# A change to a kernel

A Trainium2 kernel in raw Bass. Each change is traced through the code before it is run; then its result is given, and at the end why.

## The inputs

From the reference program:

~~~python
D_MODEL = 1024
BATCH = 1
SEQ = 512
DEPTH = 2
D_MIX = D_MODEL
GROUP = D_MIX // 4
HEAD_DIM = 64
N_HEADS = GROUP // HEAD_DIM
D_IN = 10 * GROUP
CONV_WIDTH = 31
RET_CHUNK = 128
RET_ROT_THETA = 10000.0
MOBA_BLOCK = 256
MOBA_TOPK = 3
MOBA_QCHUNK = 64
ROPE_THETA = 500000.0
ROT_DIM = HEAD_DIM // 4
POOL_WINDOWS = (2, 4, 8, 16)
POOL_GROUP = GROUP // len(POOL_WINDOWS)
D_FF = -(-8 * D_MODEL // (3 * 256)) * 256
NEG = -1e30
kernel_name = "hybrid_parallel_conv_ret_moba_pool"
_drawn_inputs = setup_inputs
def setup_inputs(seed: int = 0) -> dict:
    key = jax.random.key(seed)
    ks = jax.random.split(key, 24)
    f32 = jnp.float32
    nrm = lambda k, shp, sc: jax.random.normal(k, shp, f32) * sc
    L = DEPTH
    return {
        "x": nrm(ks[0], (BATCH, SEQ, D_MODEL), 1.0),
        "attn_pre_g": 1.0 + nrm(ks[1], (L, D_MODEL), 0.05),
        "w_in": nrm(ks[2], (L, D_MODEL, D_IN), D_MODEL ** -0.5),
        "conv_w": nrm(ks[3], (L, CONV_WIDTH, GROUP), CONV_WIDTH ** -0.5),
        "conv_b": nrm(ks[4], (L, GROUP), 0.02),
        "conv_ln_g": 1.0 + nrm(ks[5], (L, GROUP), 0.05),
        "conv_ln_b": nrm(ks[6], (L, GROUP), 0.02),
        "ret_gn_g": 1.0 + nrm(ks[7], (L, GROUP), 0.05),
        "ret_gn_b": nrm(ks[8], (L, GROUP), 0.02),
        "pool_w": nrm(ks[9], (L, len(POOL_WINDOWS), POOL_GROUP, POOL_GROUP), POOL_GROUP ** -0.5),
        "pool_b": nrm(ks[10], (L, GROUP), 0.02),
        "pool_scale": 1.0 + nrm(ks[11], (L, GROUP), 0.1),
        "w_out": nrm(ks[12], (L, D_MIX, D_MODEL), D_MIX ** -0.5),
        "attn_post_g": 1.0 + nrm(ks[13], (L, D_MODEL), 0.05),
        "ffn_pre_g": 1.0 + nrm(ks[14], (L, D_MODEL), 0.05),
        "w_gate": nrm(ks[15], (L, D_MODEL, D_FF), D_MODEL ** -0.5),
        "w_up": nrm(ks[16], (L, D_MODEL, D_FF), D_MODEL ** -0.5),
        "w_down": nrm(ks[17], (L, D_FF, D_MODEL), D_FF ** -0.5),
        "ffn_post_g": 1.0 + nrm(ks[18], (L, D_MODEL), 0.05),
    }
def setup_inputs(seed=0):
    import zlib
    import numpy as np
    out = dict(_drawn_inputs(seed))
    spreads = {}
    factors = {'conv_ln_b': 4.734, 'ret_gn_b': 5.349, 'pool_b': 2.938}
    for name, (base, spread) in spreads.items():
        noise = np.random.default_rng([zlib.crc32(name.encode()), seed]).standard_normal(out[name].shape)
        drawn = base * np.exp(spread * noise) if base else spread * noise
        out[name] = __import__('jax').numpy.asarray(drawn.astype(out[name].dtype))
    for name, factor in factors.items():
        out[name] = (out[name] * factor).astype(out[name].dtype)
    return out
~~~

## The kernel

This version passes the check below. Parts that the changes do not touch are left out, as marked.

~~~python
import math
from contextlib import ExitStack
import concourse.bass as bass
from concourse import mybir
F32 = mybir.dt.float32
F16 = mybir.dt.float16
BF16 = mybir.dt.bfloat16
I32 = mybir.dt.int32
ALU = mybir.AluOpType
ACT = mybir.ActivationFunctionType
AX_X = mybir.AxisListType.X
P = 128
DM = 1024
S = 512
L = 2
KT = DM // P
HALF = S // 2
NT = S // P
G = DM // 4
# ... lines 20 to 22 left out
FF = 2816
FT = FF // P
WINDOWS = (2, 4, 8, 16)
SLOT = 2048
PARTS = 4
# ... lines 28 to 41 left out
N_IN, N_OUT, N_GU, N_DN = 10, 4, FT, FT // 2
OUT0 = N_IN
GU0 = OUT0 + N_OUT
DN0 = GU0 + N_GU
SLOTS = DN0 + N_DN
GU_HEAD = 4
FAST = tuple(range(GU_HEAD + 1, FT))
DN_FAST = tuple(range(2, 10))
PLAIN = tuple(p for p in range(N_DN) if p not in DN_FAST)
# ... lines 51 to 56 left out
UNITS = []
# ... lines 58 to 63 left out
TAIL0 = 2 * len(DN_FAST) + 1
# ... lines 65 to 78 left out
NU = len(UNITS)
UNIT_AT = {(slot, t): i for i, (slot, tiles) in enumerate(UNITS) for t in tiles}
FIRST_OF = {slot: min(i for i in range(NU) if UNITS[i][0] == slot) for slot in range(SLOTS)}
# ... lines 82 to 90 left out
PAIR = (0, 2, 6, 4)
# ... lines 92 to 106 left out
    l, slot = n // SLOTS, n % SLOTS
# ... lines 108 to 137 left out
FREED_BY, REST = {}, []
# ... lines 139 to 148 left out
for i, (slot, tiles) in enumerate(UNITS):
# ... lines 150 to 157 left out
GU_TICK = TICK0[FIRST_OF[GU0]]
AT = [
    {
        ("pre_T", 2): 57, ("pre_T", 3): 58, ("moba_T", 0): 96, ("moba_T", 1): 107, ("moba_stage", 0): 124,
        ("moba_stage", 1): 134, ("moba_T", 2): 150, ("moba_stage", 2): 158, ("moba_stage", 3): 164,
        ("moba_stage", 4): 174, ("moba_stage", 5): 176, ("moba_Y", 0): 179, ("moba_T", 3): 180,
        ("moba_stage", 6): 184, ("conv_T", 0): 186, ("moba_stage", 7): 208, ("ret_T", 0): 211,
        ("conv_Y", 0): 211, ("ret_S", 0): 212, ("ret_O", 0): 217, ("ret_T", 1): 219, ("moba_stage", 8): 221,
        ("ret_S", 1): 225, ("ret_O", 1): 229, ("moba_stage", 9): 258, ("ret_T", 2): 277,
        ("moba_stage", 10): 280, ("ret_S", 2): 280, ("moba_stage", 11): 285, ("moba_Y", 1): 293,
        ("ret_Y", 0): 299, ("ret_T", 3): 302, ("pool_Y", 0): 304, ("ret_O", 2): 304, ("ret_S", 3): 307,
        ("ret_O", 3): 310, ("conv_T", 1): 315, ("conv_Y", 1): 327, ("ret_Y", 1): 343, ("pool_Y", 1): 350,
        ("fpre_T", 0): 372, ("fpre_T", 1): 374, ("fpre_T", 2): 415, ("fpre_T", 3): 438, ("pre_T", 0): TICKS - 12,
# ... lines 171 to 177 stand in the diff
        ("conv_Y", 0): 204, ("ret_S", 0): 205, ("ret_O", 0): 211, ("ret_T", 1): 212, ("moba_stage", 8): 218,
        ("ret_S", 1): 223, ("ret_O", 1): 227, ("moba_stage", 9): 254, ("ret_T", 2): 273, ("ret_S", 2): 277,
        ("moba_stage", 10): 278, ("moba_stage", 11): 282, ("moba_Y", 1): 290, ("ret_Y", 0): 296,
        ("pool_Y", 0): 297, ("ret_T", 3): 297, ("ret_O", 2): 302, ("ret_S", 3): 305, ("ret_O", 3): 311,
# ... lines 182 to 187 left out
for name, cols in (("cw", 2 * CW), ("cb", 2),
# ... lines 189 to 195 left out
for name, _, cols, _ in PARX_FROM:
# ... lines 197 to 200 left out
for name, cols in (("ident", P), ("tri", P), ("ident16", P // 2),
                   ("neg16", P // 2), ("rqc", NT * NH * 32), ("rqs", NT * NH * 32),
                   ("rkc", NT * NH * 32), ("rks", NT * NH * 32), ("mc", NT * NH * 8), ("ms", NT * NH * 8),
                   ("adj", 2 * 16)):
    CST[name] = CST_COLS
    CST_COLS += cols
def trunk_program(nc, x, weights, params, gains, pool_w, consts, out):
    with ExitStack() as ctx:
        def sb(name, shape, dt=F32):
            return ctx.enter_context(nc.sbuf_tensor(name, shape, dt))
        def sem(name):
            return ctx.enter_context(nc.semaphore(name))
        xs = sb("xs", [P, NT, DM])
        hT = sb("hT", [P, 2, KT, S], F16)
        R = sb("R", [P, 2048])
        Z = sb("Z", [P, 2 * (HALF + 14) + 2 * (HALF + 12) + HALF + 8 + 2 * HALF])
# ... lines 217 to 223 left out
        E = sb("E", [P, 4672])
# ... lines 225 to 229 left out
        ps = ctx.enter_context(nc.psum_tensor("ps", [P, 8 * 512], F32))
        bank = [ps[:, 512 * i:512 * (i + 1)] for i in range(8)]
# ... lines 232 to 289 left out
        yq = [E[:, 0:DM], Z[:, 0:DM], R[:, 0:DM], R[:, DM:2 * DM]]
# ... lines 291 to 298 left out
        def half(s):
            return slice(HALF * s, HALF * (s + 1))
        def span(tiles):
            return slice(P * tiles[0], P * (tiles[-1] + 1))
        def tok(t):
            return slice(P * t, P * (t + 1))
# ... lines 305 to 312 left out
        def pair(t):
            return ps[:, 512 * PAIR[t]:512 * (PAIR[t] + 2)]
# ... lines 315 to 323 left out
        unit_done = sem("unit_done")
# ... lines 325 to 390 left out
        dn_half = sem("dn_half")
        s_sum = sem("s_sum")
        s_hi = sem("s_hi")
        s_lo = sem("s_lo")
        q11_sb = sem("q11_sb")
# ... lines 396 to 401 stand in the diff
        hS_lo = sem("hS_lo")
        x_sum = sem("x_sum")
        x2_in = [sem(f"x2_in{i}") for i in range(2)]
        x1_sum = [sem(f"x1_sum{i}") for i in range(2)]
# ... lines 406 to 420 left out
        def tile_no(l, slot, t):
            return l * NU + UNIT_AT[(slot, t)] + 1
# ... lines 423 to 455 left out
        def dn_blocks(n, j, p, b0, b1):
            at = 2 * RAW * AT_QUAD[n][0] + HALF_QUADS[n][0] * RAW * j + 7 * HALF * p
            return ring_all[:, at + HALF * b0:at + HALF * b1]
# ... lines 459 to 495 left out
        def raw_freed(n):
            slot, part = n // PARTS, n % PARTS
# ... lines 498 to 500 left out
        def _(sp):
            def gain_load(g, l):
                sp.dma_start(gbc[:, g % 2, :], gains[l, g, :, :]).then_inc(gain_in[g % 2], 16)
            sp.dma_start(xs[:, 0, :], x[tok(0), :]).then_inc(x_in[0], 16)
            gain_load(1, 0)
            sp.dma_start(ident, consts[:, 0:P]).then_inc(ident_in, 16)
            sp.dma_start(xs[:, 1, :], x[tok(1), :]).then_inc(x_in[1], 16)
            for n in range(PARTS * L * SLOTS):
# ... lines 509 to 522 left out
                if n == 2 * PARTS - 1:
                    for t in range(2, NT):
                        sp.dma_start(xs[:, t, :], x[tok(t), :]).then_inc(x_in[t], 16)
# ... lines 526 to 543 left out
            for i in range(2 * NT):
                t, cols = i // 2, slice(512 * (i % 2), 512 * (i % 2 + 1))
                sp.wait_ge(out_ready, i + 1)
                sp.dma_start(out[tok(t), cols], xs[:, t, cols]).then_inc(stored, 16)
# ... lines 548 to 550 left out
        def _(pool):
# ... lines 552 to 563 left out
                nc.gpsimd.tensor_tensor(pbs, pbs, par[:, l, PAR["ps"]:PAR["ps"] + 2],
                                        ALU.mult).then_inc(setup_done, 1)
            for i, n in enumerate(FAST_SLOTS):
# ... lines 567 to 569 left out
                nc.gpsimd.dma_start(raw[:, x1, :], weights[PARTS * n, :, :],
                                    accum_op=ALU.add).then_inc(x1_sum[i % 2], 16)
                pool.wait_ge(x2_in[i % 2], 16 * (i // 2 + 1))
                nc.gpsimd.dma_start(raw[:, x2, :], weights[PARTS * n + 2, :, :],
                                    accum_op=ALU.add).then_inc(x2_sum[i % 2], 16)
        @block.tensor
        def _(pe):
            mm = nc.tensor.matmul
# ... lines 578 to 596 left out
            def unit(l, i, between):
# ... lines 598 to 601 left out
                if FIRST_OF[slot] == i and slot < DN0 and not by_parts:
                    pe.wait_ge(lo_split, PARTS * (l * SLOTS + slot + 1))
# ... lines 604 to 609 left out
                pre = {0: "pre", GU0: "fpre"}.get(slot)
                if pre == "fpre":
                    pe.wait_ge(h_lo, xno(pre, l, tiles[-1]) + 1)
                if slot < OUT0:
                    b = unit_bank(slot, s)
                    take(b, *last_read(l, slot, s))
                    for c in range(2):
                        for k in range(KT):
                            if c or k:
                                between(KT * c + k)
                            if pre and k == 0:
                                pe.wait_ge(h_lo, xno(pre, l, tiles[c]) + 1)
                            if by_parts and c == 0 and k % 2 == 0:
                                pe.wait_ge(lo_split, k // 2 + 1)
                            if slot in TOKEN_MAJOR:
                                cols, rows = slice(0, G), tok(2 * s + c)
                            else:
                                cols, rows = slice(P * c, P * (c + 1)), half(s)
# ... lines 628 to 632 left out
                elif wide:
# ... lines 634 to 637 left out
                    for c in range(2):
                        for k in range(KT):
                            if c or k:
                                between(KT * c + k)
                            cols = slice(P * c, P * (c + 1))
# ... lines 643 to 645 left out
                elif slot < GU0:
# ... lines 647 to 652 left out
                    for i, (m, c) in enumerate([(0, 0), (1, 0), (0, 1), (1, 1)]):
# ... lines 654 to 656 left out
                        cols = slice(512 * m, 512 * (m + 1))
# ... lines 658 to 662 left out
                else:
                    for m, k in enumerate(WORK[i]):
                        last = dn_plain(l, k, t, m, between)
                        if (l, t, k) == (L - 1, NT - 1, len(ITEMS) - 1):
                            last.then_inc(dn_half, 1)
                last.then_inc(unit_done, 1)
            def seven_products(l, f, between):
# ... lines 670 to 678 left out
                def product(b, q, a, first, last):
                    for k in range(KT // 2):
                        cols = slice(P * k, P * (k + 1))
                        for j, (pw, pa) in enumerate(((0, 0), (0, 1), (1, 0))):
                            ins = mm(bank[b][:, 0:HALF], quad(n, q, pw)[:, cols], a[pa][:, k, :],
                                     start=first and k == 0 and j == 0, stop=last and k == KT // 2 - 1 and j == 2,
                                     skip_group_check=True)
# ... lines 686 to 709 left out
            def dn_seven(l, k, between):
                g, p = ITEMS[k]
                n, j = l * SLOTS + DN0 + k // 2, k % 2
                first, last_ = p == DN_FAST[0], p == DN_FAST[-1]
# ... lines 714 to 725 left out
                products = (
# ... lines 727 to 731 left out
                    (2, a12, [PAIR[0] + 1, PAIR[1] + 1], y_free[0:2]),
                    (1, s4, [PAIR[0] + 1, PAIR[1] + 1], None))
                for i, (blk, a, banks, free) in enumerate(products):
                    if i:
                        between(i)
                    if first and free:
                        for b, f_ in zip(banks, free):
                            take(b, *f_)
                    for t in range(2):
                        if len(banks) == 1:
                            dst, fresh = bank[banks[0]][:, HALF * t:HALF * (t + 1)], t == 0
                        else:
                            dst, fresh = bank[banks[t]][:, half(int(blk == 1))], blk != 1
# ... lines 745 to 750 stand in the diff
                n, j = l * SLOTS + DN0 + k // 2, k % 2
                if t == (COVER_TILES[0] if k < TAIL0 else 0):
# ... lines 753 to 761 stand in the diff
                    f = 2 * p + c
                    pe.wait_ge(f_lo, fno(l, f, t))
                    for i, (pw, pa) in enumerate(((0, 0), (1, 0), (0, 1))):
                        ins = mm(bank[b][:, :], fT[:, pa, f, tok(t)], dn_quad(n, j, c, pw),
                                 start=fresh and c == 0 and i == 0, stop=c == 1 and i == 2, skip_group_check=True)
                return ins
            def h_T(kind, l, t):
                n = xno(kind, l, t)
                pe.wait_ge(xn_sb, n + 1)
                for b in (PAIR[t], PAIR[t] + 1):
                    if kind == "fpre":
# ... lines 773 to 843 left out
            def moba_T(l, t):
# ... lines 845 to 850 left out
            def moba_S(l, t, h0):
# ... lines 852 to 859 left out
                for h in (h0, h0 + 1):
                    b, r = (4, 6)[h % 2], rows_of(h)
                    mm(bank[b][:, 0:P * (t + 1)], mqT[r, t % 2, h // 2, :], mkT[r, h // 2, 0:P * (t + 1)], start=False,
                       stop=True, skip_group_check=True).then_inc(mS_ps, 1)
# ... lines 864 to 882 left out
            def moba_stage(l, s, k):
# ... lines 884 to 925 left out
            h_T("pre", 0, 1)
            for l in range(L):
                for i in range(NU):
                    unit(l, i, lambda part: small_products(l, TICK0[i] + part))
        @block.scalar
        def _(act):
            A = nc.scalar.activation
            def copy(dst, src, scale=1.0):
                return A(dst, src, ACT.Copy, scale=scale)
            def square_y(kind, l, t):
                if l < 0:
                    return
# ... lines 938 to 945 stand in the diff
                  accum_out=ssq[:, t:t + 1]).then_inc(y_sq, 1)
            def square_x(kind, l, t):
                if l == L:
                    return
                if kind == "pre" and l == 0:
                    act.wait_ge(x_in[t], 16)
                else:
                    act.wait_ge(x_upd, yno(*(("post", l) if kind == "fpre" else ("fpost", l - 1)), t) + 1)
                A(pair(t), xs[:, t, :], ACT.Square, scale=DM ** -0.5,
                  accum_out=ssq[:, 4 + t:5 + t]).then_inc(x_sq, 1)
            def h_hi_of(kind, l, t):
                if l == L:
                    return
                act.wait_ge(hT_ps, xno(kind, l, t) + 1)
                copy(hT[:, 0, :, tok(t)], pair(t).rearrange("p (k t) -> p k t", k=KT),
                     A_SCALE / RN).then_inc(h_hi, 1)
            def hi_of(src, ready, kt, l, s, scale, done):
                act.wait_ge(ready, hs(l, s) * (2 if ready is pool_y32 else 1))
                copy(ycat[:, 0, kt:kt + 2, half(s)], src, scale).then_inc(done, 1)
# ... lines 965 to 973 left out
            def glu_tanh(l, s):
                act.wait_ge(unit_done, unit_no(l, CONV_G, s))
                th_free((hb_sb, hs(l, s)))
                A(th, b256(unit_bank(CONV_G, s)), ACT.Tanh, scale=0.5 * UNSCALE).then_inc(glu_th, 1)
            def rg_tanh(l, s):
                act.wait_ge(unit_done, unit_no(l, RG, s))
# ... lines 980 to 1016 left out
            def from_unit(l, slot, s, dst, done):
                act.wait_ge(unit_done, unit_no(l, slot, s))
                copy(dst, b256(unit_bank(slot, s)), UNSCALE).then_inc(done, 1)
            def ret_T_copy(l, t):
# ... lines 1021 to 1023 left out
                copy(rT, b128(4)).then_inc(retT_sb, 1)
            def ret_O_copy(l, t):
# ... lines 1026 to 1028 left out
                copy(osb[:, t % 2, :], bank[5][:, 0:G]).then_inc(retO_sb, 1)
            def moba_in(l, s, q):
                slot, done = ((MQ, mq_sb), (MK, mk_sb))[q]
                act.wait_ge(unit_done, unit_no(l, slot, s))
# ... lines 1033 to 1036 left out
            def m_T_copy(l, t):
# ... lines 1038 to 1042 left out
                copy(mqT[:, t % 2, :, :], b128(4)[:, 0:2, :]).then_inc(mqT_sb, 1)
                copy(mkT[:, :, tok(t)], b128(4)[:, 2:4, :]).then_inc(mkT_sb, 1)
# ... lines 1045 to 1055 left out
            def m_PT_copy(l, t, h):
# ... lines 1057 to 1060 left out
                copy(pT[:, h % 2, 0:t + 1, :], b128(5)[:, 0:t + 1, :]).then_inc(mPT_sb, 1)
# ... lines 1062 to 1071 left out
            def silu(l, f, tiles):
                n = fno(l, f, tiles[0])
                act.wait_ge(unit_done, tile_no(l, GU0 + f, tiles[0]))
# ... lines 1075 to 1078 left out
            def hidden_hi(l, f, tiles):
                n = fno(l, f, tiles[0])
                act.wait_ge(f_sb, n)
                copy(fT[:, 0, f, f_cols(f, tiles)], fbuf[:, n % 2, 0:f_width(f, tiles)]).then_inc(f_hi, 1)
            def fS_hi(l, p):
# ... lines 1084 to 1089 stand in the diff
                    act.wait_ge(y0_sb, NT * (l + 1))
                for t in range(2):
                    copy(yq[t][:, 512:512 + HALF], bank[PAIR[0]][:, half(t)]).then_inc(q11_sb, 1)
            def h32_copy(l, t):
                act.wait_ge(h_lo, xno("fpre", l, t) + 1)
                copy(h32_by_tile[:, t // 2, :, P * (t % 2):P * (t % 2 + 1)],
                     pair(t).rearrange("p (k t) -> p k t", k=KT), A_SCALE / RN).then_inc(h32_in, 1)
            def hS_hi_of(l, c):
                act.wait_ge(h_sum, 4 * l + HS_SUM[c])
                copy(hS[c][:, 0], h32[:, HS_AT[c][0], HS_AT[c][1]], HS_SIGN[c]).then_inc(hS_hi, 1)
            def p1_copy(l, f):
                i = fast_no(l, f)
                act.wait_ge(p1_ps, i)
                copy(bank[gu_bank(f) + 1][:, 0:HALF], bank[gu_bank(f)][:, 0:HALF]).then_inc(p1_copied, 1)
            def u_copy(l, f):
# ... lines 1105 to 1108 left out
                copy(u_w, bank[gu_bank(f) + 1][:, 0:HALF]).then_inc(u_sb, 1)
            def v_copy(l, f):
# ... lines 1111 to 1114 left out
                copy(v_w, bank[gu_bank(f) + 1][:, 0:HALF]).then_inc(v_sb, 1)
            def head_steps(l, i0, i1):
                for i in range(i0, i1):
# ... lines 1118 to 1120 left out
                    split_hi(*FREED_BY[l * NU + FIRST_OF[GU0] + i])
            def main_steps(l, i0, i1):
                for i in range(i0, i1):
                    f, _ = HIDDEN[i]
                    new = FREED_BY[l * NU + FIRST_OF[GU0] + i - 1] if i > i0 else []
                    if i > i0:
                        silu(l, *HIDDEN[i - 1])
                    split_hi_chunks(new, 0, 1)
                    if f in FAST:
# ... lines 1130 to 1149 stand in the diff
                if n >= L * SLOTS:
                    return
                if FREE_AFTER[n] and part == 0:
                    act.wait_ge(unit_done, FREE_AFTER[n])
                i = PARTS * n + part
                if n % SLOTS >= DN0:
                    j, c = part // 2, part % 2
                    if not seven(n, j):
                        src, landed, value = raw_home(i)
                        act.wait_ge(landed, value)
                        copy(dn_quad(n, j, c, 0), src, W_SCALE).then_inc(hi_split, 1)
                    elif c == 0:
# ... lines 1162 to 1164 left out
                        copy(dn_blocks(n, j, 0, 0, 3), dn_raw(n, j)[1], W_SCALE).then_inc(hi_split, 1)
                    else:
                        act.wait_ge(x_sum, SUMS0[n] + 3 * sum(seven(n, e) for e in range(j + 1)))
                        copy(dn_blocks(n, j, 0, 3, 7), dn_sum(j), W_SCALE).then_inc(hi_split, 1)
                elif not fast(n):
                    src, landed, value = raw_home(i)
                    act.wait_ge(landed, value)
                    copy(quad(n, part, 0), src, W_SCALE).then_inc(hi_split, 1)
                elif part == 0:
                    src, landed, value = raw_home(i)
                    act.wait_ge(landed, value)
                    copy(quad(n, Q_A11, 0), src, W_SCALE).then_inc(hi_split, 1)
                elif part == 1:
# ... lines 1178 to 1180 left out
                    copy(quads2(n, Q_B22, 0), raw_pair(i + 1), W_SCALE).then_inc(hi_split, 1)
                else:
# ... lines 1183 to 1187 left out
                    copy(quads2(n, Q_X1 if part == 2 else Q_X3, 0),
                         x12_pair(n) if part == 2 else raw[:, NRAW + 2:NRAW + 4, :], W_SCALE).then_inc(hi_split, 1)
            def split_hi(*slots):
                for n in slots:
                    for part in range(PARTS):
                        split_hi_chunk(n, part)
            def split_hi_chunks(slots, c0, c1):
                k = PARTS * len(slots)
                for c in range(k * c0 // 4, k * c1 // 4):
                    split_hi_chunk(slots[c // PARTS], c % PARTS)
            square_x("pre", 0, 0)
            square_x("pre", 0, 1)
            split_hi(0)
            h_hi_of("pre", 0, 0)
            h_hi_of("pre", 0, 1)
            split_hi(1, 2)
            act.wait_ge(setup_done, SCALED + L)
            split_hi(3)
# ... lines 1206 to 1220 stand in the diff
                split_hi(z + 6)
                glu_tanh(l, 0)
                split_hi(z + 7)
                m_T_copy(l, 0)
                moba_in(l, 1, 0)
                split_hi(z + 8)
# ... lines 1227 to 1301 left out
                h_hi_of("fpre", l, 3)
# ... lines 1303 to 1309 left out
                for n in REST[l]:
                    if sums_due < 2 and FREE_AFTER[n] > l * NU + LAST_SEVEN[sums_due]:
                        q11_copy(l, sums_due)
                        sums_due += 1
# ... lines 1314 to 1328 stand in the diff
                  accum_out=ssq[:, NT - 1 + 4 * m:NT + 4 * m]).then_inc(y_sq, 1)
        @block.vector
        def _(dve):
            V = nc.vector
# ... lines 1333 to 1339 left out
            def rsqrt(cols, fill=None):
                xx, tt, yy = rsx[:, cols], rst[:, cols], rsy[:, cols]
# ... lines 1342 to 1365 left out
            def weight_sums(n, step):
# ... lines 1367 to 1371 left out
                if step == 0:
                    dve.wait_ge(lo_split, base)
                    dve.wait_ge(x1_sum[i % 2], 16 * (i // 2 + 1))
                    V.tensor_tensor(raw[:, NRAW + 2, :], raw[:, r + 1, :], raw[:, r + 2, :], ALU.add).then_inc(x_sum, 1)
                else:
                    dve.wait_ge(x_sum, done + 1)
                    V.tensor_tensor(raw[:, NRAW + 3, :], raw[:, NRAW + 2, :], raw[:, r + 3, :],
                                    ALU.add).then_inc(x_sum, 1)
            def dn_weight_sums(n, j):
                at = SUMS0[n] + 3 * (j and seven(n, 0))
                for e in range(2):
                    _, landed, value = raw_home(PARTS * n + 2 * j + e)
                    dve.wait_ge(landed, value)
                dve.wait_ge(lo_split, PARTS * n + 2 * j)
                (b12, _, b22, b21), three = dn_raw(n, j)
                x = [dn_sum(j)[:, HALF * c:HALF * (c + 1)] for c in range(4)]
                V.tensor_tensor(dn_sum(j)[:, 0:2 * HALF].rearrange("p (c t) -> p c t", c=2),
                                three[:, 0:2 * HALF].rearrange("p (c t) -> p c t", c=2),
                                b12.unsqueeze(1).to_broadcast([P, 2, HALF]), ALU.add).then_inc(x_sum, 1)
                dve.wait_ge(x_sum, at + 1)
                V.tensor_tensor(x[2], x[0], b22, ALU.add).then_inc(x_sum, 1)
                dve.wait_ge(x_sum, at + 2)
                V.tensor_tensor(x[3], x[2], b21, ALU.add).then_inc(x_sum, 1)
            def split_lo_part(slot, part):
                if slot >= L * SLOTS:
                    return
# ... lines 1398 to 1403 stand in the diff
                    weight_sums(slot, 1)
                dve.wait_ge(hi_split, n + 1)
                if slot % SLOTS >= DN0:
                    j, c = part // 2, part % 2
                    if not seven(slot, j):
                        src, at = raw_home(n)[0], [dn_quad(slot, j, c, p) for p in range(2)]
                    elif c == 0:
                        src, at = dn_raw(slot, j)[1], [dn_blocks(slot, j, p, 0, 3) for p in range(2)]
                    else:
                        src, at = dn_sum(j), [dn_blocks(slot, j, p, 3, 7) for p in range(2)]
                elif not fast(slot):
                    src, at = raw_home(n)[0], [quad(slot, part, p) for p in range(2)]
                elif part == 0:
                    src, at = raw_home(n)[0], [quad(slot, Q_A11, p) for p in range(2)]
                elif part == 1:
                    src, at = raw_pair(n + 1), [quads2(slot, Q_B22, p) for p in range(2)]
                else:
                    src = x12_pair(slot) if part == 2 else raw[:, NRAW + 2:NRAW + 4, :]
                    at = [quads2(slot, Q_X1 if part == 2 else Q_X3, p) for p in range(2)]
                V.scalar_tensor_tensor(out=at[1], in0=src, scalar=W_SCALE, in1=at[0], op0=ALU.mult,
                                       op1=ALU.subtract).then_inc(lo_split, 1)
            def split_lo(*slots):
                for slot in slots:
                    for part in range(PARTS):
                        split_lo_part(slot, part)
            def split_lo_chunks(slots, c0, c1):
                k = PARTS * len(slots)
                for c in range(k * c0 // 4, k * c1 // 4):
                    split_lo_part(slots[c // PARTS], c % PARTS)
            def h_sums(l):
# ... lines 1434 to 1439 left out
                V.tensor_tensor(h32[:, 0, 0], h32[:, 0, 0], h32[:, 1, 1], ALU.add).then_inc(h_sum, 1)
# ... lines 1441 to 1446 left out
            def c12_add(l, f):
                b = gu_bank(f)
                dve.wait_ge(u_sb, fast_no(l, f))
                V.tensor_tensor(bank[b + 2][:, 0:HALF], bank[b + 3][:, 0:HALF], u_w, ALU.add).then_inc(c12_ps, 1)
            def c22_add(l, f):
                b = gu_bank(f)
                dve.wait_ge(v_sb, fast_no(l, f))
                V.tensor_tensor(bank[b + 3][:, 0:HALF], bank[b + 3][:, 0:HALF], v_w, ALU.add).then_inc(c22_ps, 1)
            def rstd(c, mean_done, other=None):
# ... lines 1456 to 1459 left out
                else:
                    tick(V.tensor_scalar(v, ssq[:, c:c + 1], ssq[:, other:other + 1], 1e-6, ALU.add, ALU.add))
                after()
                tick(V.tensor_scalar(y.bitcast(I32), v.bitcast(I32), -0.5, RSQRT_MAGIC, ALU.mult, ALU.add))
# ... lines 1464 to 1466 left out
                tick(V.scalar_tensor_tensor(out=h, in0=h, scalar=-10.0 / 3.0, in1=h, op0=ALU.add, op1=ALU.mult))
                after()
                tick(V.scalar_tensor_tensor(out=y, in0=h, scalar=5.0, in1=y, op0=ALU.add, op1=ALU.mult))
                after()
                tick(V.tensor_scalar(h, y, y, v, ALU.mult, ALU.mult))
                after()
# ... lines 1473 to 1479 stand in the diff
                    norm_out(t)
# ... lines 1481 to 1486 stand in the diff
                                            op1=ALU.mult))
                after()
                V.scalar_tensor_tensor(out=xs[:, t, :], in0=pair(t), scalar=UNSCALE / RN, in1=xs[:, t, :],
                                       op0=ALU.mult, op1=ALU.add).then_inc(x_upd, 1)
            def norm_out(t):
                n = yno("fpost", L - 1, t)
# ... lines 1493 to 1496 left out
                for m in range(2):
                    cols = slice(512 * m, 512 * (m + 1))
                    src = bank[PAIR[t] + m][:, :]
# ... lines 1500 to 1502 left out
                    V.scalar_tensor_tensor(out=xs[:, t, cols], in0=src, scalar=UNSCALE / RN, in1=xs[:, t, cols],
                                           op0=ALU.mult, op1=ALU.add).then_inc(out_ready, 1)
            def norm_x(kind, l, t):
                if l == L:
                    return
                n = xno(kind, l, t)
                r = rstd(4 + t, (x_sq, n + 1))
                if t == 0:
                    dve.wait_ge(gain_in[1], 16 * (2 * l + (1 if kind == "pre" else 2)))
                if n > 1:
                    dve.wait_ge(hT_ps, n - 1)
                if kind == "fpre" and t == 1:
                    dve.wait_ge(convT_ps, hs(l, 1))
                    dve.wait_ge(mY_ps, hs(l, 1))
                V.scalar_tensor_tensor(out=xn[t % 2], in0=xs[:, t, :], scalar=r, in1=gbc[:, 1, :], op0=ALU.mult,
                                       op1=ALU.mult).then_inc(xn_sb, 1)
            def h_lo_of(kind, l, t):
                if l == L:
                    return
                dve.wait_ge(h_hi, xno(kind, l, t) + 1)
                V.scalar_tensor_tensor(out=hT[:, 1, :, tok(t)], in0=pair(t).rearrange("p (k t) -> p k t", k=KT),
                                       scalar=A_SCALE / RN, in1=hT[:, 0, :, tok(t)], op0=ALU.mult,
                                       op1=ALU.subtract).then_inc(h_lo, 1)
# ... lines 1526 to 1530 left out
            def glu(l, s):
                dve.wait_ge(unit_done, unit_no(l, CONV_A, s))
# ... lines 1533 to 1539 left out
            def conv(l, s, n):
                if (l, s) not in taps_done:
# ... lines 1542 to 1545 left out
                    if s == 0:
                        dve.wait_ge(hT_ps, xno("pre", l, NT - 1) + 1)
# ... lines 1548 to 1603 left out
            def ret_rotate(l, s, q):
                slot = (RQ, RK)[q]
                dve.wait_ge(unit_done, unit_no(l, slot, s))
# ... lines 1607 to 1613 left out
            def moba_rotate(l, s):
                dve.wait_ge(mq_sb, hs(l, s))
                dve.wait_ge(mk_sb, hs(l, s))
                if s == 0:
                    dve.wait_ge(hT_ps, xno("pre", l, NT - 2) + 1)
                    dve.wait_ge(consts_in, 16)
                for q in range(2):
                    u = mqk[:, q, :, :].rearrange("p t (a d) -> p (t a) d", d=HD)[:, :, 0:16].rearrange(
                        "p a (h d) -> p a h d", h=2)
                    ins = rotate(u, u, table("mc", s, 8), table("ms", s, 8), 2 * NH, 8)
                    if q == 0:
                        scratch_read[:] = [(dve_tick, tick(ins))]
                    else:
                        ins.then_inc(mrot, 1)
                        scratch_read[:] = [(mrot, hs(l, s))]
# ... lines 1629 to 1742 left out
            def hidden_lo(l, f, tiles):
                n, w = fno(l, f, tiles[0]), P * len(tiles)
                dve.wait_ge(f_hi, n)
                cols, w = f_cols(f, tiles), f_width(f, tiles)
                V.tensor_tensor(fT[:, 1, f, cols], fbuf[:, n % 2, 0:w], fT[:, 0, f, cols],
                                ALU.subtract).then_inc(f_lo, 1)
            def fS_sums(l, p):
# ... lines 1750 to 1762 left out
                V.tensor_tensor(f_sum[:, 3 * HALF:4 * HALF], f_sum[:, 2 * HALF:3 * HALF], f_all[:, 0:HALF],
                                ALU.add).then_inc(s_sum, 1)
# ... lines 1765 to 1770 left out
            def q_sums(l, g):
                i = 6 * (2 * l + g)
                dve.wait_ge(unit_done, l * NU + LAST_SEVEN[g] + 1)
# ... lines 1774 to 1777 left out
                for t in range(2):
                    V.tensor_tensor(yq[2 + t][:, 512 + HALF:DM], p6[:, half(t)], yq[t][:, 512:512 + HALF],
                                    ALU.add).then_inc(q_sb, 1)
                dve.wait_ge(q_sb, i + 2)
                V.tensor_tensor(yq23[:, :, 512:512 + HALF], p7[:, :].rearrange("p (t c) -> p t c", t=2),
                                yq23[:, :, 512 + HALF:DM], ALU.add).then_inc(q_sb, 1)
                for t in range(2):
                    V.scalar_tensor_tensor(out=yq[t][:, 512 + HALF:DM], in0=p5[:, half(t)], scalar=-1.0,
                                           in1=yq[2 + t][:, 512 + HALF:DM], op0=ALU.mult,
                                           op1=ALU.subtract).then_inc(q_sb, 1)
                dve.wait_ge(q_sb, i + 5)
                V.scalar_tensor_tensor(out=yq23[:, :, 512 + HALF:DM], in0=p5[:, :].rearrange("p (t c) -> p t c", t=2),
                                       scalar=-1.0, in1=yq23[:, :, 512:512 + HALF], op0=ALU.mult,
                                       op1=ALU.subtract).then_inc(q_sb, 1)
            def y0_sums(l):
                dve.wait_ge(q_sb, 6 * (2 * l + 1))
                for t in COVER_TILES:
# ... lines 1795 to 1812 stand in the diff
                    if i:
                        hidden_lo(l, *HIDDEN[i - 1])
                    split_lo(*FREED_BY[l * NU + FIRST_OF[GU0] + i])
            def main_steps(l, i0, i1):
# ... lines 1817 to 1842 stand in the diff
            def zero(l):
                dve.wait_ge(unit_done, unit_no(l, CONV_A, 0))
                tick(V.memset(state, 0.0))
                zeroed[0] = tick(V.memset(ubuf[:, :, 0:16], 0.0))
# ... lines 1847 to 1849 left out
            norm_x("pre", 0, 0)
            norm_x("pre", 0, 1)
            split_lo_part(0, 0)
            h_lo_of("pre", 0, 0)
            for part in range(1, PARTS):
                split_lo_part(0, part)
            h_lo_of("pre", 0, 1)
            split_lo(1, 2)
            dve.wait_ge(setup_done, SCALED + L)
            split_lo(3)
# ... lines 1860 to 1877 stand in the diff
                split_lo(z + 7)
                conv(l, 0, 18)
                m_max(l, 0, 0)
                conv(l, 0, 1)
                m_max(l, 0, 1)
                conv(l, 0, 1)
                moba_rotate(l, 1)
                m_max(l, 0, 2)
                conv(l, 0, 2)
                split_lo(z + 8)
# ... lines 1888 to 1993 left out
                for n in REST[l]:
                    if sums_due < 2 and FREE_AFTER[n] > l * NU + LAST_SEVEN[sums_due]:
                        q_sums(l, sums_due)
                        if sums_due == 0:
                            y0_sums(l)
                        sums_due += 1
                    split_lo(n)
                for g in range(sums_due, 2):
# ... lines 2002 to 2018 stand in the diff
    ang = (np.arange(S, dtype=np.float32)[:, None] * inv[None, :].astype(np.float32)).astype(np.float32)
    return np.cos(ang), np.sin(ang)
def constants():
    import numpy as np
# ... lines 2023 to 2059 left out
    for slot, blk in BLOCK_OF.items():
# ... lines 2061 to 2095 left out
~~~

## The check

Each version is built for the chip and then run in the instruction-level simulator with its race detector on. The run must end, and the outputs must be finite and agree with the reference within bounds. A version can fail by a data race, a semaphore race, a deadlock, NaN or inf, wrong values, a read of memory that it has not written, or a refusal by the build. The simulator fills memory that was never written with NaN and refuses most reads of bytes that still belong to an earlier tile.

## Change 1, to the kernel above

~~~diff
--- before.py
+++ after.py
@@ -171,7 +171,7 @@
         ("pre_T", 1): TICKS - 2,
     },
     {
-        ("pre_T", 2): 39, ("pre_T", 3): 63, ("moba_T", 0): 65, ("moba_T", 1): 82, ("moba_stage", 0): 106,
+        ("pre_T", 2): 33, ("pre_T", 3): 56, ("moba_T", 0): 70, ("moba_T", 1): 82, ("moba_stage", 0): 106,
         ("moba_stage", 1): 116, ("moba_T", 2): 124, ("moba_stage", 2): 144, ("moba_stage", 3): 151,
         ("moba_T", 3): 159, ("moba_stage", 4): 160, ("moba_stage", 5): 161, ("moba_Y", 0): 165,
         ("moba_stage", 6): 170, ("conv_T", 0): 172, ("moba_stage", 7): 198, ("ret_T", 0): 202,
@@ -396,6 +396,8 @@
         q_sb = sem("q_sb")
         y0_sb = sem("y0_sb")
         y_add = sem("y_add")
+        y0_in = sem("y0_in")
+        y1_in = sem("y1_in")
         h32_in = sem("h32_in")
         h_sum = sem("h_sum")
         hS_hi = sem("hS_hi")
@@ -745,6 +747,9 @@
                         for c, (pw, pa) in enumerate(((0, 0), (1, 0), (0, 1))):
                             ins = mm(dst, a[pa][:, tok(t)], dn_blocks(n, j, pw, blk, blk + 1),
                                      start=first and fresh and c == 0, stop=last_ and c == 2, skip_group_check=True)
+                        if first and g and blk == 6:
+                            mm(bank[banks[t]][:, half(1)], a[0][:, tok(t)], dn_blocks(n, j, 0, blk, blk + 1),
+                               start=False, stop=True, skip_group_check=True)
                 return ins
             def dn_plain(l, k, t, m, between):
                 g, p = ITEMS[k]
@@ -753,9 +758,15 @@
                     pe.wait_ge(lo_split, PARTS * n + 2 * j + 2)
                 tail0 = g == 0 and k > TAIL0
                 b = PAIR[t] + (0 if tail0 else 1)
-                fresh = tail0 and p == PLAIN[0]
-                if fresh:
+                fresh = tail0 and p == PLAIN[0] and t == 0
+                if tail0 and p == PLAIN[0]:
                     take(b, x_upd, yno("fpost", l, t) + 1)
+                    if t:
+                        pe.wait_ge(y0_in, 5 * l + 2 * t - 1)
+                if k == TAIL0 and t:
+                    pe.wait_ge(y1_in, (NT - 1) * l + t)
+                    if t > 1:
+                        pe.wait_ge(y0_in, 5 * l + 2 * t - 2)
                 for c in range(2):
                     if m or c:
                         between(2 * m + c)
@@ -938,8 +949,10 @@
                 n = yno(kind, l, t)
                 if kind == "post":
                     act.wait_ge(unit_done, tile_no(l, OUT0 + N_OUT - 1, t))
+                elif t == 0:
+                    act.wait_ge(y_add, l + 1)
                 else:
-                    act.wait_ge(y_add, NT * l + t + 1)
+                    act.wait_ge(unit_done, tile_no(l, SLOTS - 1, t))
                 if n:
                     act.wait_ge(y_sq, n)
                 A(sink[:, :], pair(t), ACT.Square, scale=UNSCALE * DM ** -0.5,
@@ -1084,6 +1097,11 @@
                 act.wait_ge(s_sum, 3 * fS_no(l, p))
                 copy(fS_w[p][:, 0, :], f_sum[:, 0:3 * HALF]).then_inc(s_hi, 1)
                 copy(fT[:, 0, 2 * p, half(1)], f_sum[:, 3 * HALF:4 * HALF]).then_inc(s_hi, 1)
+            def y0_copy(l, t):
+                act.wait_ge(q_sb, 6 * (2 * l + 2))
+                if t > 1:
+                    copy(bank[PAIR[t] + 1][:, half(1)], yq[t][:, 512 + HALF:DM]).then_inc(y0_in, 1)
+                copy(bank[PAIR[t]][:, :], yq[t][:, 0:512]).then_inc(y0_in, 1)
             def q11_copy(l, g):
                 act.wait_ge(unit_done, l * NU + LAST_SEVEN[g] + 1)
                 if g:
@@ -1130,20 +1148,27 @@
                         p1_copy(l, f)
                     fp = HIDDEN[i - 1][0]
                     due = fp % 2 and in_seven(fp)
-                    if not due:
+                    late = due or f >= FT - 2
+                    if not late:
                         split_hi_chunks(new, 1, 2)
                     hidden_hi(l, *HIDDEN[i - 1])
-                    if due:
-                        fS_hi(l, fp // 2)
                     if f in FAST:
                         u_copy(l, f)
                     if due:
+                        fS_hi(l, fp // 2)
+                    if late:
                         split_hi_chunks(new, 1, 2)
-                    split_hi_chunks(new, 2, 3)
+                    else:
+                        split_hi_chunks(new, 2, 3)
                     if f in FAST:
                         v_copy(l, f)
+                    if f == FT - 1:
+                        break
+                    if late:
+                        split_hi_chunks(new, 2, 3)
                     split_hi_chunks(new, 3, 4)
                 silu(l, *HIDDEN[i1 - 1])
+                split_hi_chunks(FREED_BY[l * NU + FIRST_OF[GU0] + i1 - 2], 2, 4)
                 split_hi(*FREED_BY[l * NU + FIRST_OF[GU0] + i1 - 1])
                 hidden_hi(l, *HIDDEN[i1 - 1])
             def split_hi_chunk(n, part):
@@ -1206,15 +1231,15 @@
             for l in range(L):
                 z = l * SLOTS
                 if l:
-                    split_hi(z + 2)
+                    square_y("fpost", l - 1, 3)
                 square_x("pre", l, 2)
-                if l:
-                    split_hi(z + 3)
-                square_y("fpost", l - 1, 3)
-                square_x("pre", l, 3)
+                if l == 0:
+                    square_x("pre", l, 3)
                 split_hi(z + 4)
                 h_hi_of("pre", l, 2)
                 moba_in(l, 0, 0)
+                if l:
+                    square_x("pre", l, 3)
                 h_hi_of("pre", l, 3)
                 split_hi(z + 5)
                 moba_in(l, 0, 1)
@@ -1314,15 +1339,25 @@
                     split_hi(n)
                 for g in range(sums_due, 2):
                     q11_copy(l, g)
+                for t in range(1, NT):
+                    y0_copy(l, t)
+                z = (l + 1) * SLOTS
+                if l + 1 < L:
+                    split_hi(z + 2)
                 square_y("fpost", l, 0)
+                if l + 1 < L:
+                    split_hi(z + 3)
                 square_x("pre", l + 1, 0)
                 square_y("fpost", l, 1)
-                square_x("pre", l + 1, 1)
                 h_hi_of("pre", l + 1, 0)
-                h_hi_of("pre", l + 1, 1)
-                square_y("fpost", l, 2)
+                if l + 1 < L:
+                    square_x("pre", l + 1, 1)
+                    square_y("fpost", l, 2)
+                    h_hi_of("pre", l + 1, 1)
+                else:
+                    square_y("fpost", l, 2)
             for i, m in enumerate((1, 0)):
-                act.wait_ge(y_add, NT * L + i)
+                act.wait_ge(*((dn_half, 1) if m else (unit_done, tile_no(L - 1, SLOTS - 1, NT - 1))))
                 if i == 0:
                     act.wait_ge(y_sq, yno("fpost", L - 1, NT - 1))
                 A(sink[:, 512 * m:512 * (m + 1)], bank[PAIR[NT - 1] + m][:, :], ACT.Square, scale=UNSCALE * DM ** -0.5,
@@ -1398,6 +1433,9 @@
                 n = PARTS * slot + part
                 if slot % SLOTS >= DN0 and seven(slot, part // 2) and part % 2 == 0:
                     dn_weight_sums(slot, part // 2)
+                lo_part(slot, part)
+            def lo_part(slot, part):
+                n = PARTS * slot + part
                 if fast(slot) and part == 1:
                     weight_sums(slot, 0)
                 if fast(slot) and part == 2:
@@ -1473,7 +1511,7 @@
                 tick(V.scalar_tensor_tensor(out=y, in0=h, scalar=-64.0 / 3.0, in1=y, op0=ALU.add, op1=ALU.mult))
                 after()
                 return y
-            def norm_y(kind, l, t):
+            def norm_y(kind, l, t, between=None):
                 if l < 0:
                     return
                 if (kind, l) == ("fpost", L - 1):
@@ -1481,6 +1519,8 @@
                     return
                 n = yno(kind, l, t)
                 r = rstd(t, (y_sq, n + 1))
+                if between:
+                    between()
                 if t == 0:
                     dve.wait_ge(gain_in[0], 16 * (2 * l + (1 if kind == "post" else 2)))
                 tick(V.scalar_tensor_tensor(out=pair(t), in0=pair(t), scalar=r, in1=gbc[:, 0, :], op0=ALU.mult,
@@ -1795,18 +1835,15 @@
                     dve.wait_ge(unit_done, l * NU + COVERED[t] + 1)
                     V.tensor_tensor(yq[t][:, 0:512], bank[PAIR[t] + 1][:, :], yq[t][:, 512:DM],
                                     ALU.add).then_inc(y0_sb, 1)
-            def y_sum(l, t):
-                if l < 0:
-                    return
+            def y1_sum(l, t):
                 dve.wait_ge(q_sb, 6 * (2 * l + 2))
-                if (l, t) != (L - 1, NT - 1):
-                    dve.wait_ge(unit_done, tile_no(l, SLOTS - 1, t))
-                    V.tensor_tensor(pair(t), pair(t), yq[t], ALU.add).then_inc(y_add, 1)
-                    return
-                for m in (1, 0):
-                    dve.wait_ge(*((dn_half, 1) if m else (unit_done, tile_no(l, SLOTS - 1, t))))
-                    b = bank[PAIR[t] + m][:, :]
-                    V.tensor_tensor(b, b, yq[t][:, 512 * m:512 * (m + 1)], ALU.add).then_inc(y_add, 1)
+                cols = slice(0, 512 if t == 1 else HALF)
+                b = bank[PAIR[t] + 1][:, cols]
+                V.tensor_tensor(b, b, yq[t][:, 512:DM][:, cols], ALU.add).then_inc(y1_in, 1)
+            def y_sum(l):
+                dve.wait_ge(q_sb, 6 * (2 * l + 2))
+                dve.wait_ge(unit_done, tile_no(l, SLOTS - 1, 0))
+                V.tensor_tensor(pair(0), pair(0), yq[0], ALU.add).then_inc(y_add, 1)
             def head_steps(l, i0, i1):
                 for i in range(i0, i1):
                     hidden(l, *HIDDEN[i])
@@ -1817,26 +1854,43 @@
                 for i in range(i0, i1):
                     f, _ = HIDDEN[i]
                     new = FREED_BY[l * NU + FIRST_OF[GU0] + i - 1] if i > i0 else []
-                    split_lo_chunks(new, 0, 1)
+                    down = f >= FT - 2
+                    if down:
+                        dn_weight_sums(new[0], 0)
+                    else:
+                        split_lo_chunks(new, 0, 1)
                     if i > i0:
                         hidden(l, *HIDDEN[i - 1])
                     fp = HIDDEN[i - 1][0]
                     due = fp % 2 and in_seven(fp)
                     if due:
                         fS_sums(l, fp // 2)
-                    else:
+                    elif not down:
                         split_lo_chunks(new, 1, 2)
                     hidden_lo(l, *HIDDEN[i - 1])
                     if f in FAST:
                         c12_add(l, f)
                     if due:
                         fS_lo(l, fp // 2)
+                    if down:
+                        for part in range(2):
+                            lo_part(new[0], part)
+                        if f == FT - 2:
+                            dn_weight_sums(new[0], 1)
+                            c22_add(l, f)
+                            for part in range(2, PARTS):
+                                lo_part(new[0], part)
+                        else:
+                            c22_add(l, f)
+                        continue
+                    if due:
                         split_lo_chunks(new, 1, 2)
                     split_lo_chunks(new, 2, 3)
                     if f in FAST:
                         c22_add(l, f)
                     split_lo_chunks(new, 3, 4)
                 hidden(l, *HIDDEN[i1 - 1])
+                split_lo_chunks(FREED_BY[l * NU + FIRST_OF[GU0] + i1 - 2], 2, 4)
                 split_lo(*FREED_BY[l * NU + FIRST_OF[GU0] + i1 - 1])
                 hidden_lo(l, *HIDDEN[i1 - 1])
             zeroed = [0]
@@ -1860,18 +1914,25 @@
             for l in range(L):
                 z = l * SLOTS
                 if l:
-                    split_lo(z + 2)
-                    y_sum(l - 1, 3)
+                    split_lo_part(z + 4, 0)
+                    split_lo_part(z + 4, 1)
                 norm_x("pre", l, 2)
                 if l:
-                    split_lo(z + 3)
-                norm_y("fpost", l - 1, 3)
-                norm_x("pre", l, 3)
-                split_lo(z + 4)
-                h_lo_of("pre", l, 2)
-                h_lo_of("pre", l, 3)
-                split_lo(z + 5)
-                moba_rotate(l, 0)
+                    norm_y("fpost", l - 1, 3)
+                    h_lo_of("pre", l, 2)
+                    norm_x("pre", l, 3)
+                    split_lo_part(z + 4, 2)
+                    split_lo_part(z + 4, 3)
+                    h_lo_of("pre", l, 3)
+                    moba_rotate(l, 0)
+                    split_lo(z + 5)
+                else:
+                    norm_x("pre", l, 3)
+                    split_lo(z + 4)
+                    h_lo_of("pre", l, 2)
+                    h_lo_of("pre", l, 3)
+                    split_lo(z + 5)
+                    moba_rotate(l, 0)
                 split_lo(z + 6)
                 glu(l, 0)
                 conv(l, 0, 10)
@@ -2002,17 +2063,26 @@
                     q_sums(l, g)
                     if g == 0:
                         y0_sums(l)
-                y_sum(l, 0)
+                for t in range(1, NT):
+                    y1_sum(l, t)
+                z = (l + 1) * SLOTS
+                split_lo_part(z + 2, 0)
+                split_lo_part(z + 2, 1)
+                y_sum(l)
+                split_lo_part(z + 2, 2)
+                split_lo_part(z + 2, 3)
                 norm_y("fpost", l, 0)
+                split_lo_part(z + 3, 0)
+                split_lo_part(z + 3, 1)
                 norm_x("pre", l + 1, 0)
-                y_sum(l, 1)
                 norm_y("fpost", l, 1)
+                h_lo_of("pre", l + 1, 0)
                 norm_x("pre", l + 1, 1)
-                h_lo_of("pre", l + 1, 0)
-                y_sum(l, 2)
-                h_lo_of("pre", l + 1, 1)
-                norm_y("fpost", l, 2)
-            y_sum(L - 1, NT - 1)
+                def meanwhile():
+                    split_lo_part(z + 3, 2)
+                    split_lo_part(z + 3, 3)
+                    h_lo_of("pre", l + 1, 1)
+                norm_y("fpost", l, 2, meanwhile)
             norm_out(NT - 1)
 def rotary_table(dim, theta, np):
     inv = 1.0 / (theta ** (np.arange(0, dim, 2, dtype=np.float32) / np.float32(dim)))
~~~

### Trace

1. Hunks in order.
 - AT[1]: `pre_T` 2 and 3 and `moba_T` 0 move to ticks 33, 56 and 70.
 - New semaphores `y0_in` and `y1_in`.
 - `dn_seven`: one extra matmul for blk 6 in group g=1, into `half(1)`.
 - `dn_plain`: `fresh` only for t=0, with new waits on `y0_in` and `y1_in`.
 - `square_y`: waits `y_add` for t=0, else `unit_done`.
 - ScalarE `y0_copy` writes the banks of `pair(1..3)` from `yq`.
 - ScalarE `main_steps`: split order changed around `u_copy` and `v_copy`.
 - ScalarE layer start and end: z+2, z+3 moved earlier. The final squares wait on the PE.
 - VectorE: `lo_part` split out, `norm_y` gets `between`, `y1_sum` is new, `y_sum` serves tile 0 only, and the layer start and end are reordered.

2. `y0_in` counts. The increments are one for t=1, two for t=2 and two for t=3, so 5 per layer. `dn_plain` asks for 5l+2t-1: 1, 3, 5 in layer 0 and 6, 8, 10 in layer 1. The copy to `bank[PAIR[t]]` is the increment numbered 1, 3, 5. At `k == TAIL0` it asks for 5l+2t-2: 2 for t=2 and 4 for t=3, which are the `half(1)` copies. The counts agree.

3. `y1_in` counts. There are three increments per layer, t=1,2,3. The wait `(NT - 1) * l + t` gives 1, 2, 3, then 4, 5, 6. Each semaphore has one producer engine in order, so no other increment can meet the wait.

4. Are the written bits set where ScalarE or VectorE seeds? The Trainium skill's PSUM page says those engines do not change the bits, so a matmul without start adds only where an earlier matmul set them. `bank[PAIR[t]]`: the single-bank products write `HALF * t:HALF * (t + 1)` for t=0,1, the whole bank. `bank[PAIR[1] + 1]`: blk 2 writes `half(0)` and blk 1 writes `half(1)`. `bank[PAIR[2] + 1]` and `bank[PAIR[3] + 1]`: blk 6 goes only to `half(0)`, and its start clears the bank. The added matmul, `start=False`, sets `half(1)` after that start. Its data is replaced by `copy(bank[PAIR[t] + 1][:, half(1)], yq[t][:, 512 + HALF:DM])`. The full product list is left out, but the printed part fits.

5. Values. For t=1, `y1_sum` adds all 512 columns to bank 3 and `y0_copy` fills bank 2. For t=2,3, `y1_sum` adds 256 columns and ScalarE fills the other 256. Each column gets `yq` once. Tile 0 keeps its fresh start and is added afterwards by `y_sum(l)`. No sum is lost or doubled.

6. `y_add`: tile 0 increments it once per layer, and `square_y` asks for l+1. The final squares wait on `dn_half` for m=1 and on the last `unit_done` for m=0. The seeds are already in those banks, since the PE waited for them. This closes.

7. Reuse of `yq` after the ScalarE reads. The copies precede `square_y("fpost", l, 0)` on ScalarE. VectorE waits on `y_sq` before the next `xn` write, and later units follow the PE's `y0_in` waits. Buffers rewritten in the next layer are therefore reached only behind those waits.

8. VectorE `main_steps` at f=20: fp=19 is due. `dn_weight_sums(new[0], 0)` waits on `lo_split` 4n, already reached. Then come `fS_sums`, `hidden_lo`, `c12_add`, `fS_lo`, parts 0 and 1, sums for j=1, `c22_add`, and parts 2 and 3. ScalarE runs part 0, `hidden_hi`, `u_copy`, `fS_hi`, part 1, `v_copy`, and parts 2 and 3. Each wait of one of these two engines on the other has its producer earlier on the other queue.

9. At f=21 VectorE does parts 0 and 1, then `c22_add`, then `continue`. ScalarE does parts 0 and 1, `v_copy`, then `break`. Both finish with chunks 2 to 4 of `FREED_BY[... + i1 - 2]`, the same list as `new`. With one slot that is parts 2 and 3, and `split_lo_part` supplies the j=1 sums. No part is dropped or doubled. The list's contents are left out.

10. Can the early splits of z+2, z+3 and z+4 deadlock? They wait on `FREE_AFTER`, whose values are left out. Issue order of slots is still rising on both engines. `h_lo_of("pre", l + 1, 1)` in `meanwhile` needs `pre_T` 1 at TICKS-2, whose `xn` is already produced, and needs nothing from `norm_y` 2. The printed lines show no cycle.

11. Layer 1 start: `square_x` 3 comes after `moba_in(l, 0, 0)`, and `pre_T` 3 sits at tick 56. It needs the MQ unit of half 0 before that tick. The slot number is left out; `moba_T` 0 follows at 70, which is consistent with an early unit.

12. Which banks do ScalarE and VectorE touch together between `q_sums(l, 1)` and TAIL0? ScalarE: `act.wait_ge(q_sb, 6 * (2 * l + 2))`, then bank 2, bank 7 columns 256 to 511, bank 6, bank 5 columns 256 to 511, bank 4. VectorE: `dve.wait_ge(q_sb, 6 * (2 * l + 2))`, then read and write of bank 3, bank 7 columns 0 to 255, bank 5 columns 0 to 255. Both start from the same `q_sb` value.

13. Is there an edge between the two uses of bank 7? `y1_sum` waits only on `q_sb`. `y0_copy` waits only on `q_sb`. `y0_in` and `y1_in` are awaited by the PE alone. Neither engine waits for the other. The bytes are disjoint, but the bank and all four quadrants are the same. The PSUM page states that ScalarE against VectorE on one bank and quadrant collides even at disjoint columns.

14. Rough timing with that skill's cycle table: bank 3 on VectorE takes about (120+512)/0.96, 660 ns. Bank 2 on ScalarE takes about (172+512)/1.2, 570 ns. Bank 7 then starts near 570 ns on ScalarE and near 660 ns on VectorE, and each use lasts over 300 ns. They overlap. Bank 5 has the same missing order.

15. Weighing. Counts, seeds and values close, and the splits show no cycle in the printed lines. The place left open is bank 7 (and bank 5), shared by `y0_copy` and `y1_sum` with no order, in layer 0 already. The forecast is a PSUM bank conflict, with real doubt whether disjoint columns are reported.

Verdict before the run: it fails with a data race (chance of passing: 46 in 100).

### Result

The version failed with a data race.

~~~text
PsumBankConflict: PSUM bank conflict (core 0): Activation WRITE(ps) and the earlier DVE WRITE(ps) both use PSUM bank 7, partitions 0-31, and nothing orders them: the earlier instruction is DVE instruction #861 and engine Activation is only synchronized with DVE instructions through #859.
Prior Instruction I-14462 : DVE TensorTensor wait:S[q_sb]>=12 out=[dt.float32@ps_set+3584:[[4096, 128], [1, 256]]] in=[dt.float32@ps_set+3584:[[4096, 128], [1, 256]], dt.float32@R_set+512:[[2048, 128], [1, 256]]] op=AluOpType.add  update:S[y1_in]++1
Current Instruction I-11493 : ACT Activation wait:S[q_sb]>=12 out=[dt.float32@ps_set+3840:[[4096, 128], [1, 256]]] in=[dt.float32@R_set+768:[[2048, 128], [1, 256]], 0, 1, 0] func=ActivationFunctionType.Copy  update:S[y0_in]++1
~~~

## Trying a fix

Step 13 found this fault. DVE #861 is `y1_sum` for tile 2, columns 0 to 255 of bank 7; ScalarE's `y0_copy` writes columns 256 to 511. Both wait only for `q_sb` 12, which orders DVE through #859. Bank 5 needs the same edge.

~~~diff
--- before.py
+++ after.py
@@ -1101,4 +1101,5 @@
                 act.wait_ge(q_sb, 6 * (2 * l + 2))
                 if t > 1:
+                    act.wait_ge(y1_in, (NT - 1) * l + t)
                     copy(bank[PAIR[t] + 1][:, half(1)], yq[t][:, 512 + HALF:DM]).then_inc(y0_in, 1)
                 copy(bank[PAIR[t]][:, :], yq[t][:, 0:512]).then_inc(y0_in, 1)
~~~

ScalarE now enters bank 7 after `y1_in` 2 and bank 5 after 3, or 5 and 6 in layer 1, so the sums precede the copies. `y1_sum` waits only for `q_sb`, and the earlier splits and `q11_copy` stand before `y0_copy`, so no cycle closes. No count changes. The risk is a second fault in the reordered splits or the reuse of `yq`, which the first one hid; passing is the likelier outcome. Chance of passing: 75 in 100.

The patched version passed the check.

The run confirms that the added wait clears the bank conflict and that no second fault stood behind it in this check; the patched version was not run on a chip. The patch cures the fault and keeps the change. It holds the copies of tiles 2 and 3 until `y1_sum` for their own tile is done: the whole-bank copies of tiles 2 and 3 follow the half copies, so they wait too, though `y1_sum` does not touch their banks. The copy of tile 1 may still overlap any `y1_sum`, and the copies of tile 2 may overlap `y1_sum` for tile 3, which uses another bank.

## Why change 1 failed

The deciding rule is the one on the Trainium skill's PSUM page: two engines on one bank and quadrant collide even at disjoint columns, and colliding writes are mostly dropped. A chip would be harmed whenever the two accesses overlap (not run).

Before the change `y_sum` on VectorE alone added `yq` to these banks, and ScalarE read the sums in `square_y`, or for the last layer's tile 3 in the two final squares, only after `y_add`.

The trace in hindsight. The forecast was right. Steps 12 and 13 decide it, and they hold. Step 1 says too much of `y0_copy`: of the two banks of `pair(1)` it writes bank 2 alone, and bank 3 is left to `y1_sum`, as steps 5 and 12 have it. Step 14 is an estimate, because it uses the PSUM→SBUF rows for writes into PSUM, and the check needed no overlap in time. Steps 4 (banks of blk 6 and of the single-bank products), 7 (where `xn` lies), 9 (one slot per list), 10 (`FREE_AFTER`) and 11 (the MQ slot number) rest on left-out lines. The result settles step 15's doubt: disjoint columns are reported. Step 14's remark on bank 5 is borne out by the code, and the patched version orders that pair by the same wait; the run reported bank 7 alone.

To carry over. When a change divides one PSUM bank by columns between two engines, on the same quadrants, look for a wait, direct or through a third engine, that orders one engine's access to that bank after the other's; a common starting semaphore and a later PE wait on both order nothing between them.
